# A change to a kernel

A Trainium2 kernel in raw Bass. Each change is traced through the code before it is run; then its result is given, and at the end why.

## The inputs

From the reference program:

~~~python
D_MODEL = 1024
BATCH = 1
SEQ = 128
DEPTH = 1
DEC_BATCH = 1
DEC_SEQ = 512
PAST_LEN = 256
GRID_W = 64
GLA_HEADS = 4
GLA_DK = 64
GLA_DV = 128
GLA_QK = GLA_HEADS * GLA_DK
GLA_V = GLA_HEADS * GLA_DV
GLA_LOWRANK = 16
GLA_GATE_NORM = 16.0
GLA_CHUNK = 64
NA_HEADS = 8
NA_HD = 64
NA_W = NA_HEADS * NA_HD
NA_WIN_ROWS = 8
NA_WIN_COLS = 16
D_FF = 2816
CONV_W = 3
EPS = 1e-6
Q_BLOCK = 128
IN_SIZES = (GLA_QK, GLA_QK, GLA_V, GLA_V, GLA_LOWRANK, GLA_LOWRANK, NA_W, NA_W, NA_W, D_MODEL, D_MODEL)
D_IN = sum(IN_SIZES)
kernel_name = 'hybrid_gla_natten_prefix_dit_step'
_drawn_inputs = setup_inputs
def setup_inputs(seed: int = 0) -> dict:
    key = jax.random.key(seed)
    ks = jax.random.split(key, 28)
    nrm = lambda kk, shape, s=1.0: jax.random.normal(kk, shape, jnp.float32) * s
    gain = lambda kk, shape: 1.0 + 0.02 * jax.random.normal(kk, shape, jnp.float32)
    L = DEPTH
    return {
        'x_prompt': nrm(ks[0], (BATCH, SEQ, D_MODEL)),
        'x_sample': nrm(ks[1], (DEC_BATCH, DEC_SEQ, D_MODEL)),
        'c': nrm(ks[2], (DEC_BATCH, D_MODEL)),
        'cache_na_k': nrm(ks[3], (DEC_BATCH, L, PAST_LEN, NA_HEADS, NA_HD)),
        'cache_na_v': nrm(ks[4], (DEC_BATCH, L, PAST_LEN, NA_HEADS, NA_HD)),
        'state_gla_fwd': nrm(ks[5], (DEC_BATCH, L, GLA_HEADS, GLA_DK, GLA_DV), 2.0),
        'state_gla_bwd': nrm(ks[6], (DEC_BATCH, L, GLA_HEADS, GLA_DK, GLA_DV), 2.0),
        'c_ctx': nrm(ks[7], (D_MODEL,)),
        'w_ada': nrm(ks[8], (L, D_MODEL, 6 * D_MODEL), 0.3 * D_MODEL ** -0.5),
        'b_ada': nrm(ks[9], (L, 6 * D_MODEL), 0.02),
        'g_norm_mix': gain(ks[10], (L, D_MODEL)),
        'w_in': nrm(ks[11], (L, D_MODEL, D_IN), D_MODEL ** -0.5),
        'w_alpha_fwd': nrm(ks[12], (L, GLA_LOWRANK, GLA_QK), GLA_LOWRANK ** -0.5),
        'b_alpha_fwd': nrm(ks[13], (L, GLA_QK), 0.1),
        'w_alpha_bwd': nrm(ks[14], (L, GLA_LOWRANK, GLA_QK), GLA_LOWRANK ** -0.5),
        'b_alpha_bwd': nrm(ks[15], (L, GLA_QK), 0.1),
        'g_gla_norm': gain(ks[16], (L, GLA_DV)),
        'g_q_norm': gain(ks[17], (L, NA_HD)),
        'g_k_norm': gain(ks[18], (L, NA_HD)),
        'rpb': nrm(ks[19], (L, NA_HEADS, 2 * NA_WIN_ROWS - 1, 2 * NA_WIN_COLS - 1), 0.1),
        'w_gla_o': nrm(ks[20], (L, GLA_V, D_MODEL), GLA_V ** -0.5),
        'w_na_o': nrm(ks[21], (L, NA_W, D_MODEL), NA_W ** -0.5),
        'w_out': nrm(ks[22], (L, D_MODEL, D_MODEL), D_MODEL ** -0.5),
        'g_norm_ffn': gain(ks[23], (L, D_MODEL)),
        'w_up': nrm(ks[24], (L, D_MODEL, 2 * D_FF), D_MODEL ** -0.5),
        'w_conv': nrm(ks[25], (L, CONV_W, 2 * D_FF), CONV_W ** -0.5),
        'b_conv': nrm(ks[26], (L, 2 * D_FF), 0.02),
        'w_down': nrm(ks[27], (L, D_FF, D_MODEL), D_FF ** -0.5),
    }
def setup_inputs(seed=0):
    import zlib
    import numpy as np
    out = dict(_drawn_inputs(seed))
    spreads = {}
    factors = {'cache_na_k': 8.0,
     'cache_na_v': 7.984,
     'state_gla_fwd': 8.0,
     'state_gla_bwd': 8.0,
     'g_gla_norm': 37.787,
     'g_q_norm': 8.0,
     'g_k_norm': 8.049,
     'rpb': 8.0,
     'w_na_o': 2.776,
     'g_norm_ffn': 8.0,
     'b_conv': 8.0}
    for name, (base, spread) in spreads.items():
        noise = np.random.default_rng([zlib.crc32(name.encode()), seed]).standard_normal(out[name].shape)
        drawn = base * np.exp(spread * noise) if base else spread * noise
        out[name] = __import__('jax').numpy.asarray(drawn.astype(out[name].dtype))
    for name, factor in factors.items():
        out[name] = (out[name] * factor).astype(out[name].dtype)
    return out
~~~

## The kernel

This version passes the check below. Parts that the changes do not touch are left out, as marked.

~~~python
from contextlib import ExitStack
import concourse.bass as bass
from concourse import mybir
P = 128
F32 = mybir.dt.float32
F32R = mybir.dt.float32r
U8 = mybir.dt.uint8
I32 = mybir.dt.int32
ACT = mybir.ActivationFunctionType
ALU = mybir.AluOpType
AX = mybir.AxisListType
D = 1024
NK = D // P
SAMPLE, CONTEXT = 512, 128
TOK = SAMPLE + CONTEXT
NT = TOK // P
HALF = TOK // 2
BANK = 512
PAST = 256
GH, DK, DV = 4, 64, 128
NH, HD = 8, 64
GRID_W, ROWS = 64, 8
GC = 16
WR, WC = 8, 16
D_FF = 2816
NF = D_FF // P
EPS = 1e-6
MASKED = -8e30
IN_Z = 1536
IN_NA, IN_MGLA, IN_MNA = 1568, 3104, 4128
C_Z = 0
C_GLA = 1
C_NA = C_GLA + 12
C_MG = C_NA + 12
C_POST = C_MG + 8
C_OUT = C_POST + 16
C_UP = C_OUT + 8
C_DOWN = C_UP + 2 * NF
DOWN_K = [8, 7, 7]
ADA_FIRST = 16
ADA_SLOTS = 6
ADA_HI = 4
ADA_LAG = 2
ADA_REST = 48 - ADA_FIRST
# ... lines 45 to 47 left out
KEYS = [(0, 2, 384), (0, 3, 0), (1, 3, 0), (2, 2, 640)]
N_LEVEL = 8
def hybrid_dit_step(nc, x_prompt, x_sample, c, cache_k, cache_v, state_f, state_b, c_ctx, w_ada, b_ada,
# ... lines 51 to 53 left out
    with ExitStack() as ctx:
        base = 16512
        def at(name, offset, shape, dt=F32):
            return nc.alloc_sbuf_tensor_at(name, [P] + list(shape), dt, offset=base + offset)
        def sem(name):
            return ctx.enter_context(nc.semaphore(name))
        ident = at("ident", 0, [P])
# ... lines 61 to 63 left out
        mod = at("mod", 3072, [48, 2])
        a1 = at("a1", 3456, [NK, 2])
        a2 = at("a2", 3456, [NK, 2])
# ... lines 67 to 70 left out
        RAW = 3712
# ... lines 72 to 74 left out
        H = RAW + 24576
        h_hi = at("h_hi", H, [NK, TOK], F32R)
        h_lo = at("h_lo", H + 20480, [NK, TOK], F32R)
        R = H + 40960
# ... lines 79 to 83 left out
        xT = at("xT", R + 107616, [NK, TOK])
        x_sq = at("x_sq", R + 87136, [2, TOK])
        rstd = at("rstd", R + 92256, [TOK])
        h_t = at("h_t", R + 94816, [TOK])
        h_f = at("h_f", R + 97376, [2, TOK])
        cond_sig = at("cond_sig", R + 102496, [2 * NK])
        cond = at("cond", R + 102560, [2, NK])
        rpb_rows = at("rpb_rows", R + 0, [NH, ROWS, 31])
# ... lines 92 to 105 left out
        Y = at("Y", R + 87040, [4, NT, P + 1])
        U = at("U", R + 97376, [12, TOK])
        A = at("A", R + 107616, [2, NT, 2, P])
        kt = at("kt", R + 97376, [2, NT, 256])
        S = at("S", R + 87040, [2, 4, 2, DV])
# ... lines 111 to 125 left out
        bias = at("bias", R + 88064, [2, 896])
# ... lines 127 to 146 left out
        zeros = at("zeros", R + 67584, [HALF])
        x2 = at("x2", R + 123008, [NK, TOK])
        rstd2 = at("rstd2", R + 0, [TOK])
        h2_t = at("h2_t", R + 2560, [TOK])
        h2_f = at("h2_f", R + 5120, [2, TOK])
        ua = at("ua", R + 0, [TOK + 3])
        ug = at("ug", R + 2592, [TOK + 3])
        ca = at("ca", R + 5184, [TOK + 1])
# ... lines 155 to 157 left out
        yT = at("yT", R + 0, [2, TOK])
        y_tok = at("y_tok", R + 5120, [2, NT, P])
        PJ = ctx.enter_context(nc.psum_tensor("PJ", [P, 4 * BANK], F32))
        PA = ctx.enter_context(nc.psum_tensor("PA", [P, 4 * BANK], F32))
        def halves(ps, pair):
            return ps[:, pair * 2 * BANK:(pair + 1) * 2 * BANK].rearrange("p (b n) -> p b n", b=2)[:, :, 0:HALF]
        def by_half(t):
            return t.rearrange("p (b n) -> p b n", b=2)
# ... lines 166 to 173 left out
        hi_done, lo_done, slot_freed = sem("hi_done"), sem("lo_done"), sem("slot_freed")
# ... lines 175 to 177 left out
        xt_ps, xt_cp, xt_sq, xt_st = sem("xt_ps"), sem("xt_cp"), sem("xt_sq"), sem("xt_st")
        kct_ps, kct_cp = sem("kct_ps"), sem("kct_cp")
        rows_set, mod_ps, mod_set, a1_set = sem("rows_set"), sem("mod_ps"), sem("mod_set"), sem("a1_set")
        rs_ln, rs_done = sem("rs_ln"), sem("rs_done")
        ht_set, hf_set, hhi_set, hlo_set = sem("ht_set"), sem("hf_set"), sem("hhi_set"), sem("hlo_set")
        bias8_set = sem("bias8_set")
        tile_ready, tile_freed = sem("tile_ready"), sem("tile_freed")
        la_ps, la_abs, la_exp, la_ln, la_min, la_sub, la_sum = (sem(n) for n in (
# ... lines 186 to 207 left out
        xc_in = [sem("xc_in0"), sem("xc_in1")]
        out_ps, xc_ps, xc_cp, x2_set, x2_sqd, x2_st, zero_set = (sem(n) for n in (
            "out_ps", "xc_ps", "xc_cp", "x2_set", "x2_sqd", "x2_st", "zero_set"))
        rs2_ln, rs2_done, h2t_set, h2f_set, h2hi_set, h2lo_set, pad_set = (sem(n) for n in (
            "rs2_ln", "rs2_done", "h2t_set", "h2f_set", "h2hi_set", "h2lo_set", "pad_set"))
        up_ps, ua_set, ug_set, ca_step, cg_step, silu_set, prod_set, acthi_set, actlo_set = (sem(n) for n in (
            "up_ps", "ua_set", "ug_set", "ca_step", "cg_step", "silu_set", "prod_set", "acthi_set", "actlo_set"))
        dn_ps, y_set, yt_ps, y_cp, y_stored = (sem(n) for n in ("dn_ps", "y_set", "yt_ps", "y_cp", "y_stored"))
        w_in_v = w_in[0].rearrange("(k p) n -> p k n", p=P)
        w_ada_v = w_ada[0].rearrange("(k p) n -> p k n", p=P)
        w_go_v = w_gla_o[0].rearrange("(k p) n -> p k n", p=P)
# ... lines 219 to 223 left out
        ys_v = y_sample[0].rearrange("(t p) d -> p t d", p=P)
# ... lines 225 to 227 left out
            def chunk(slot, n, src, col, free, k=8, src2=None):
                if free is not None:
                    sp.wait_ge(lo_done, free)
                    sp.sem_inc(slot_freed, 1)
                if src2 is None:
                    sp.dma_start(wraw[:, slot, 0:4, :], src[:, n:n + 4, bass.ds(col, P)]).then_inc(raw_in[slot], 16)
                    sp.dma_start(wraw[:, slot, 4:k, :], src[:, n + 4:n + k, bass.ds(col, P)]).then_inc(raw_in[slot], 16)
                else:
                    sp.dma_start(wraw[:, slot, 0:4, :], src[:, 0:4, bass.ds(col, P)]).then_inc(raw_in[slot], 16)
                    sp.dma_start(wraw[:, slot, 4:8, :], src2[:, 0:4, bass.ds(col, P)]).then_inc(raw_in[slot], 16)
            def ada_piece(at_, q):
                return w_ada_v[:, 2 * q:2 * q + 2, at_:at_ + 4 * P] if isinstance(at_, int) else \
                    w_ada_v[:, 2 * q:2 * q + 2, bass.ds(at_, 4 * P)]
# ... lines 241 to 262 left out
            def ada_rest_piece(a, at_):
                sp.dma_start(ada_rest[:, a, :, :], ada_piece(at_, a)).then_inc(ada2_in[a], 16)
# ... lines 265 to 296 left out
            def lo(slot, ready, k=8):
                pool.wait_ge(hi_done, ready)
                pool.tensor_tensor(wlo[:, slot, 0:k, :], wraw[:, slot, 0:k, :],
                                   whi[:, slot, 0:k, :].bitcast(F32), ALU.subtract).then_inc(lo_done, 1)
# ... lines 301 to 349 left out
        def _(pe):
            def project(slot, ready, hi, lo, ps, pair, k0=0, k1=8, w0=0, start=True, stop=True, done=None):
                if ready is not None:
                    pe.wait_ge(lo_done, ready)
                for k in range(k0, k1):
                    for b in range(2):
                        out = ps[:, (2 * pair + b) * BANK:(2 * pair + b) * BANK + HALF]
                        tok = slice(b * HALF, (b + 1) * HALF)
                        pe.matmul(out, whi[:, slot, w0 + k, :], hi(k)[:, tok], start=start and k == k0, stop=False)
                        pe.matmul(out, whi[:, slot, w0 + k, :], lo(k)[:, tok], start=False, stop=False)
                    for b in range(2):
                        out = ps[:, (2 * pair + b) * BANK:(2 * pair + b) * BANK + HALF]
                        tok = slice(b * HALF, (b + 1) * HALF)
                        mm = pe.matmul(out, wlo[:, slot, w0 + k, :], hi(k)[:, tok], start=False, stop=stop and k == k1 - 1)
                if done is not None:
                    mm.then_inc(done, 1)
# ... lines 366 to 372 left out
            def x_stats(f):
                pe.wait_ge(xt_sq, f + 1)
                for b in range(2):
                    mm = pe.matmul(PJ[:, b * BANK:b * BANK + HALF], ones[:, :], x_sq[:, f % 2, b * HALF:(b + 1) * HALF],
                                   start=f == 0, stop=f == NK - 1)
                mm.then_inc(xt_st, 1)
            def modulation(out, w_hi, w_lo, q):
                for k in range(2):
                    pe.matmul(out, cond4[:, 2 * q + k, :], w_hi[:, k, :], start=q == 0 and k == 0, stop=False)
                    mm = pe.matmul(out, cond4[:, 2 * q + k, :], w_lo[:, k, :], start=False, stop=q == 3 and k == 1)
                return mm
            for f in range(NK + ADA_LAG):
                if f < NK:
                    if f == 1:
                        pe.wait_ge(cvec_done, 1)
                    if f >= 2:
                        pe.wait_ge(xt_cp, f - 1)
                    for t in range(NT):
                        tr = pe.transpose(PA[:, (f % 2) * 1024 + t * P:(f % 2) * 1024 + (t + 1) * P],
                                          x_rows[:, t, f * P:(f + 1) * P], ident[:, :])
                    tr.then_inc(xt_ps, 1)
                if 1 <= f <= NK:
                    x_stats(f - 1)
                if f >= ADA_LAG:
                    if f == ADA_LAG:
                        pe.wait_ge(cond_done, 3)
                    for a in (2 * (f - ADA_LAG), 2 * (f - ADA_LAG) + 1):
                        pe.wait_ge(ada_lod, a + 1)
                        if a % 4 == 0 and a >= 8:
                            pe.wait_ge(rows_set, a // 4 - 1)
# ... lines 403 to 440 left out
            def next_bank():
                n = bank_seq[0]
                bank_seq[0] += 1
                if n >= 4:
                    pe.wait_ge(lv_cp, n - 3)
                return (n % 4) * BANK
            def v_rows():
                pe.wait_ge(tile_freed, 9)
                pe.wait_ge(la_abs, 4)
                pe.wait_ge(la_min, 4)
                for t in range(NT):
                    at_ = next_bank()
                    for f in range(4):
                        tr = pe.transpose(PA[:, at_ + f * P:at_ + (f + 1) * P], U[:, 4 + f, t * P:(t + 1) * P], ident[:, :])
                    tr.then_inc(vt_ps, 1)
            def level(n):
                w = n % 2
                pe.wait_ge(lv_set, n + 1)
                for r in range(2):
                    for t0 in (0, 2, 4):
                        at_ = next_bank()
                        for t in range(t0, min(t0 + 2, NT)):
                            for dt in range(2):
                                o = at_ + ((t - t0) * 2 + dt) * P
                                mm = pe.matmul(PA[:, o:o + P], lvl[64 * r:64 * r + 64, w, 2 + dt, t * P:(t + 1) * P],
                                               lvl[64 * r:64 * r + 64, w, dt, t * P:(t + 1) * P], start=True, stop=True)
                        mm.then_inc(lv_ps, 1)
            def key_rows():
                for d in range(2):
                    pe.wait_ge(lv_set, N_LEVEL + d + 1)
                    for t0 in (0, 2, 4):
                        at_ = next_bank()
                        for t in range(t0, min(t0 + 2, NT)):
                            for dt in range(2):
                                o = at_ + ((t - t0) * 2 + dt) * P
                                tr = pe.transpose(PA[:, o:o + P], lvl[:, d, 2 + dt, t * P:(t + 1) * P], ident[:, :])
                        tr.then_inc(kt_ps, 1)
# ... lines 478 to 612 left out
            def rest(j, pieces_):
                for a in pieces_:
                    pe.wait_ge(ada2_lod, j * 4 + (a + 1))
                    modulation(PA[0:4, 1024:1536], ada_rest_hi[:, a % 2], ada_rest_lo[:, a], a).then_inc(ada2_used, 1)
# ... lines 617 to 630 left out
                mm.then_inc(ada2_ps, 1)
            pe.wait_ge(mixlo_set, NK)
            pe.wait_ge(ada2_cp, NK)
            pe.wait_ge(zero_set, 2)
            for b in range(2):
                pe.matmul(PA[:, (2 + b) * BANK:(2 + b) * BANK + HALF], ones[:, :], zeros[:, :], start=True, stop=False)
            def x2_stats(slot, stop):
                for b in range(2):
                    mm = pe.matmul(PA[:, (2 + b) * BANK:(2 + b) * BANK + HALF], ones[:, :],
                                   x2_sq[:, slot, b * HALF:(b + 1) * HALF], start=False, stop=stop)
                mm.then_inc(x2_st, 1)
            mh = lambda k: mix_hi[:, k, :]
            ml = lambda k: mix_lo[:, k, :]
            with pe.Fori(0, 4) as i:
                for b in range(2):
                    if b == 0:
                        pe.wait_ge(x2_set, i * 2)
                    project((b + 1) % 2, i * 2 + (C_OUT + b + 1), mh, ml, PJ, b, done=out_ps)
                    pe.wait_ge(xc_in[b], i * 32 + 32)
                    pe.wait_ge(xc_cp, i * 2 + b)
# ... lines 651 to 654 left out
                    x2_stats((b + 1) % 2, False)
            pe.wait_ge(x2_sqd, NK)
            x2_stats(1, True)
            pe.wait_ge(h2lo_set, NK)
            with pe.Fori(0, NF) as j:
                pe.wait_ge(ua_set, j)
                project(1, j * 2 + (C_UP + 1), hh, hl, PJ, 0, done=up_ps)
                pe.wait_ge(ug_set, j)
                project(0, j * 2 + (C_UP + 2), hh, hl, PJ, 1, done=up_ps)
            pe.wait_ge(actlo_set, NF)
            with pe.Fori(0, 4) as i:
                for b in range(2):
                    pe.wait_ge(y_set, i * 2)
                    k0 = 0
                    for q in range(3):
                        n = 3 * b + q
                        project((n + 1) % 2, i * 6 + (C_DOWN + n + 1), lambda k, k0=k0: act_hi[:, k0 + k, :],
                                lambda k, k0=k0: act_lo[:, k0 + k, :], PJ, b, k1=DOWN_K[q],
                                start=q == 0, stop=q == 2, done=dn_ps)
                        k0 += DOWN_K[q]
                        if n == 3:
                            pe.wait_ge(y_set, i * 2 + 1)
                            pe.wait_ge(y_cp, i * 2)
                            for t in range(NT):
                                tr = pe.transpose(PA[:, t * P:(t + 1) * P], yT[:, 0, t * P:(t + 1) * P], ident[:, :])
                            tr.then_inc(yt_ps, 1)
                pe.wait_ge(y_set, i * 2 + 2)
                for t in range(NT):
                    tr = pe.transpose(PA[:, 1024 + t * P:1024 + (t + 1) * P], yT[:, 1, t * P:(t + 1) * P], ident[:, :])
                tr.then_inc(yt_ps, 1)
        def level_view(x, w):
            return lvl[:, x[0], 2 * x[1]:2 * x[1] + 2, :].rearrange("p d (t a b c) -> p (d t a) b c", t=NT, b=2, c=w)
        def y_view(d):
            return Y[:, 2 * d:2 * d + 2, :, :].rearrange("p d t n -> p (d t) n")
        @block.scalar
        def _(act):
            def on_constant():
                act.wait_ge(const_set, 4)
            def hi(slot, loaded):
                act.wait_ge(raw_in[slot], loaded * 32)
                act.activation(whi[:, slot, :, :], wraw[:, slot, :, :], ACT.Copy).then_inc(hi_done, 1)
            conv = w_conv[0].rearrange("t (r n) -> t r n", n=P)
            act.dma_start(vec_rows[V_C:V_C + 8, 1, :], c[0].rearrange("(r n) -> r n", n=P)).then_inc(cvec_in, 16)
            act.dma_start(vec_rows[V_CCTX:V_CCTX + 8, 1, :], c_ctx.rearrange("(r n) -> r n", n=P)).then_inc(cvec_in, 16)
            act.dma_start(pick[0:4, :], tables[0:4, 1280:1282]).then_inc(tab_in, 16)
# ... lines 700 to 707 left out
            act.activation(cond_sig[:, :], vec[:, 1, V_C:V_C + 16], ACT.Sigmoid).then_inc(cond_sg, 1)
            act.wait_ge(const_set, 4)
            for f in range(NK + ADA_LAG):
                if f < NK:
                    act.wait_ge(xt_cp, f + 1)
                    if f >= 2:
                        act.wait_ge(xt_st, f - 1)
                    act.activation(x_sq[:, f % 2, :], xT[:, f, :], ACT.Square).then_inc(xt_sq, 1)
                if f >= ADA_LAG:
                    for a in (2 * (f - ADA_LAG), 2 * (f - ADA_LAG) + 1):
                        act.wait_ge(ada_in[a % ADA_SLOTS], 16 * (a // ADA_SLOTS + 1))
                        if a >= ADA_HI:
                            act.wait_ge(ada_used, a - ADA_HI + 1)
                        act.activation(ada_hi[:, a % ADA_HI], ada_first[:, a % ADA_SLOTS], ACT.Copy).then_inc(ada_hid, 1)
            act.wait_ge(xt_st, NK)
            act.activation(by_half(rstd[:, :]), halves(PJ, 0), ACT.Ln, bias=eps[:, :], scale=1.0 / D).then_inc(rs_ln, 1)
            act.wait_ge(rs_ln, 1)
            act.activation(rstd[:, :], rstd[:, :], ACT.Exp, scale=-0.5).then_inc(rs_done, 1)
            act.wait_ge(kct_ps, 1)
            act.activation(kcT[:, :, :].rearrange("p a b -> p (a b)"), PA[:, 0:1024], ACT.Copy).then_inc(kct_cp, 1)
            act.wait_ge(rpb_moved, 16 * GC)
            act.dma_start(window[:, :], tables[:, 384:384 + 896]).then_inc(mask_in, 16)
            act.dma_start(level_mask[:, :, :].bitcast(I32), level_masks).then_inc(mask_in, 16)
            hi(0, 1)
            for k in range(NK):
                act.wait_ge(hf_set, k + 1)
                act.activation(h_hi[:, k, :], h_f[:, k % 2, :], ACT.Copy).then_inc(hhi_set, 1)
            hi(1, 1)
            act.wait_ge(bias8_set, 1)
            act.wait_ge(tile_ready, 1)
# ... lines 738 to 790 left out
            def gla_square(hd):
                act.activation(og_sq[:, hd % 2, :], oT[:, hd, :], ACT.Square).then_inc(og_sqd, 1)
# ... lines 793 to 854 left out
            def rest_hi(j, a):
                act.wait_ge(ada2_in[a], j * 16 + 16)
                act.wait_ge(ada2_used, j * 4 + max(a - 1, 0))
                act.activation(ada_rest_hi[:, a % 2], ada_rest[:, a], ACT.Copy).then_inc(ada2_hid, 1)
# ... lines 859 to 872 left out
            with act.Fori(0, 4) as i:
                for b in range(2):
# ... lines 875 to 877 left out
                    act.wait_ge(xc_ps, i * 2 + (b + 1))
                    act.activation(x2[:, bass.ds(i * 2 + b, 1), :], PA[:, 0:TOK].unsqueeze(1), ACT.Copy).then_inc(xc_cp, 1)
                    on_constant()
                    act.wait_ge(x2_set, i * 2 + (b + 1))
                    act.wait_ge(x2_st, i * 2 + b)
                    act.activation(x2_sq[:, b:b + 1, :], x2[:, bass.ds(i * 2 + b, 1), :], ACT.Square).then_inc(x2_sqd, 1)
            act.wait_ge(x2_st, NK + 1)
            act.activation(by_half(rstd2[:, :]), halves(PA, 1), ACT.Ln, bias=eps[:, :], scale=1.0 / D).then_inc(rs2_ln, 1)
            act.wait_ge(rs2_ln, 1)
            act.activation(rstd2[:, :], rstd2[:, :], ACT.Exp, scale=-0.5).then_inc(rs2_done, 1)
            for k in range(NK):
                act.wait_ge(h2f_set, k + 1)
                act.activation(h_hi[:, k, :], h2_f[:, k % 2, :], ACT.Copy).then_inc(h2hi_set, 1)
            act.wait_ge(pad_set, 2)
            with act.Fori(0, NF) as j:
                for b, (u, step, done) in enumerate(((ua, ca_step, ua_set), (ug, cg_step, ug_set))):
                    act.wait_ge(up_ps, j * 2 + (b + 1))
                    hi((b + 1) % 2, j + (30 + b))
                    act.wait_ge(step, j * 3)
# ... lines 897 to 904 left out
                act.activation(act_hi[:, bass.ds(j, 1), 0:SAMPLE], ca[:, 0:SAMPLE].unsqueeze(1), ACT.Copy)
                act.activation(act_hi[:, bass.ds(j, 1), SAMPLE:TOK], ca[:, SAMPLE + 1:TOK + 1].unsqueeze(1), ACT.Copy)\
                   .then_inc(acthi_set, 1)
            def down(i, last):
                for n in range(6):
                    act.wait_ge(dn_ps, i * 6 + (n + 1))
                    if not (last and n >= 4):
                        hi((n + 1) % 2, i * 3 + ((C_DOWN + 2 + n) // 2 + 1))
                    if n in (3, 5):
                        b = 0 if n == 3 else 1
                        act.wait_ge(yt_ps, i * 2 + (b + 1))
                        act.wait_ge(y_stored, i * 64)
                        act.activation(y_tok[:, b, :, :].rearrange("p t n -> p (t n)"), PA[:, b * 1024:b * 1024 + TOK],
                                       ACT.Copy).then_inc(y_cp, 1)
                        act.wait_ge(y_cp, i * 2 + (b + 1))
                        act.dma_start(ys_v[:, :, bass.ds(i * 256 + b * P, P)], y_tok[:, b, 0:4, :]).then_inc(y_stored, 16)
                        act.dma_start(y_prompt[0][:, bass.ds(i * 256 + b * P, P)], y_tok[:, b, 4, :]).then_inc(y_stored, 16)
            with act.Fori(0, 3) as i:
                down(i, False)
            down(3, True)
            act.wait_ge(y_stored, 16 * 16)
            act.wait_ge(ko_stored, 4 * 16)
            act.wait_ge(s_stored, 2 * 16)
            act.wait_ge(nv_stored, 16)
        @block.vector
        def _(dve):
            def bc(ap, shape):
                return ap.to_broadcast(shape)
            def on_constant():
                dve.wait_ge(const_set, 4)
# ... lines 935 to 949 left out
            def rows_out(g):
                dve.wait_ge(ada_used, 4 * g + 4)
                dve.tensor_copy(mod_rows[0:4, g, :], PJ[0:4, (2 + g % 2) * BANK:(3 + g % 2) * BANK]).then_inc(rows_set, 1)
            for f in range(NK + ADA_LAG):
# ... lines 954 to 956 left out
                if f >= ADA_LAG:
                    for a in (2 * (f - ADA_LAG), 2 * (f - ADA_LAG) + 1):
                        dve.wait_ge(ada_hid, a + 1)
                        dve.tensor_tensor(ada_lo[:, a % ADA_SLOTS], ada_first[:, a % ADA_SLOTS],
                                          ada_hi[:, a % ADA_HI].bitcast(F32), ALU.subtract).then_inc(ada_lod, 1)
                    if f - ADA_LAG >= 2 and (f - ADA_LAG) % 2 == 0:
                        rows_out((f - ADA_LAG) // 2 - 1)
            rows_out(3)
            dve.wait_ge(vec_ps, 3)
            dve.tensor_copy(vec[:, 0, 0:ROWS_0], PA[:, 1024:1024 + ROWS_0])
# ... lines 967 to 974 left out
            dve.wait_ge(a1_set, 1)
            dve.tensor_tensor(a1[:, :, :], a1[:, :, :], bc(vec[:, 0, V_GMIX:V_GMIX + NK].unsqueeze(2), [P, NK, 2]),
                              ALU.mult).then_inc(a1_set, 1)
            def modulated(src, rs, t, f, sc_, sh, t_set, f_set, hi_set, lo_set):
                def low(k):
                    dve.wait_ge(hi_set, k + 1)
                    dve.tensor_tensor(h_lo[:, k, :], f[:, k % 2, :], h_hi[:, k, :].bitcast(F32), ALU.subtract)\
                       .then_inc(lo_set, 1)
                for k in range(NK):
                    if k >= 1:
                        dve.wait_ge(f_set, k)
                    dve.tensor_tensor(t[:, :], src[:, k, :], rs[:, :], ALU.mult).then_inc(t_set, 1)
                    dve.wait_ge(t_set, k + 1)
                    if k >= 2:
                        dve.wait_ge(lo_set, k - 1)
                    dve.tensor_scalar(f[:, k % 2, 0:SAMPLE], t[:, 0:SAMPLE], sc_[:, k, 0:1], sh(k, 0), ALU.mult, ALU.add)
                    dve.tensor_scalar(f[:, k % 2, SAMPLE:TOK], t[:, SAMPLE:TOK], sc_[:, k, 1:2], sh(k, 1), ALU.mult, ALU.add)\
                       .then_inc(f_set, 1)
                    if k >= 1:
                        low(k - 1)
                low(NK - 1)
            dve.wait_ge(a1_set, 2)
            dve.wait_ge(rs_done, 1)
            modulated(xT, rstd, h_t, h_f, a1, lambda k, r: mod[:, k, r:r + 1], ht_set, hf_set, hhi_set, hlo_set)
            dve.memset(Y[:, :, :, 0:1], 0.0).then_inc(const_set, 1)
            for m in range(4):
                dve.wait_ge(la_abs, m + 1)
# ... lines 1002 to 1019 left out
            def copied(ins):
                ins.then_inc(lv_cp, 1)
                bank_seq[0] += 1
            def bank():
                return (bank_seq[0] % 4) * BANK
# ... lines 1025 to 1033 left out
                    def tokens(y, first):
                        return y[:, :, first:first + P].rearrange("p m (a b c) -> p m a b c", b=2, c=w)[:, :, :, 0, :]
                    def border(y):
                        v = y[:, :, w:w + P - w + 1:2 * w] if pairs > 1 else y[:, :, w:w + 1]
                        return v.unsqueeze(3).to_broadcast(sh)
                    q = lvl[:, b, 0:2, :].rearrange("p d (t a b c) -> p (d t) a b c", t=NT, b=2, c=w)
                    k = lvl[:, b, 2:4, :].rearrange("p d (t a b c) -> p (d t) a b c", t=NT, b=2, c=w)
                    def later(y, first):
                        if pairs == 1:
                            return y[:, :, first:first + w].unsqueeze(2)
                        return y[:, :, first - w:first - w + P].rearrange("p m (a b c) -> p m a b c", b=2, c=w)[:, :, :, 1, :]
# ... lines 1045 to 1058 left out
            def decayed(n):
                dve.wait_ge(lv_exp, n)
                dve.tensor_tensor(lvl[:, n % 2, :, :], lvl[:, n % 2, :, :], U[:, 0:4, :], ALU.mult).then_inc(lv_set, 1)
            def score_copy(n):
                for r in range(2):
                    for g, t0 in enumerate((0, 2, 4)):
                        nt = min(2, NT - t0)
                        dve.wait_ge(lv_ps, 6 * n + 3 * r + g + 1)
                        copied(dve.copy_predicated(
                            A[:, r, t0:t0 + nt, :, :].rearrange("p t d n -> p (t d) n"),
                            bc(level_mask[:, n, :].unsqueeze(1), [P, 2 * nt, P]),
                            PA[:, bank():bank() + nt * 256].rearrange("p (m n) -> p m n", n=P)))
# ... lines 1071 to 1107 left out
            def gla_low(hd):
                dve.wait_ge(og_hid, hd + 1)
                dve.tensor_tensor(og_lo[:, hd, :], oT[:, hd, :], og_hi[:, hd, :].bitcast(F32), ALU.subtract)\
                   .then_inc(og_lod, 1)
# ... lines 1112 to 1194 left out
            dve.tensor_tensor(a2[:, :, :], a2[:, :, :], bc(vec[:, 0, V_GFFN:V_GFFN + NK].unsqueeze(2), [P, NK, 2]),
                              ALU.mult).then_inc(mod_all, 1)
            dve.wait_ge(mod_all, 2)
            dve.memset(zeros[:, :], 0.0).then_inc(zero_set, 1)
            dve.memset(x2_sq[:, 1, :], 0.0).then_inc(zero_set, 1)
            def pieces(pair):
                o = pair * 2 * BANK
                return ((slice(0, HALF), PJ[:, o:o + HALF], 0),
                        (slice(HALF, SAMPLE), PJ[:, o + BANK:o + BANK + SAMPLE - HALF], 0),
                        (slice(SAMPLE, TOK), PJ[:, o + BANK + SAMPLE - HALF:o + BANK + HALF], 1))
            with dve.Fori(0, 4) as i:
                for b in range(2):
                    dve.wait_ge(xc_cp, i * 2 + (b + 1))
                    dve.wait_ge(out_ps, i * 2 + (b + 1))
                    for cols, ps, req in pieces(b):
                        x_ = x2[:, bass.ds(i * 2 + b, 1), cols]
                        ins = dve.scalar_tensor_tensor(
                            out=x_, in0=ps.unsqueeze(1),
                            scalar=mod[:, bass.ds(i * 2 + (2 * NK + b), 1), req:req + 1].rearrange("p a b -> p (a b)"),
                            in1=x_, op0=ALU.mult, op1=ALU.add)
                    ins.then_inc(x2_set, 1)
            dve.wait_ge(rs2_done, 1)
            modulated(x2, rstd2, h2_t, h2_f, a2, lambda k, r: mod[:, 3 * NK + k, r:r + 1], h2t_set, h2f_set, h2hi_set, h2lo_set)
            dve.wait_ge(h2lo_set, NK)
            dve.memset(ua[:, :], 0.0).then_inc(pad_set, 1)
            dve.memset(ug[:, :], 0.0).then_inc(pad_set, 1)
            n = TOK + 1
            def tap(s, col):
                return vec[:, s, bass.ds(col, 1)]
# ... lines 1224 to 1255 left out
_INS = ["x_prompt", "x_sample", "c", "cache_na_k", "cache_na_v", "state_gla_fwd", "state_gla_bwd", "c_ctx", "w_ada",
        "b_ada", "g_norm_mix", "w_in", "w_alpha_fwd", "b_alpha_fwd", "w_alpha_bwd", "b_alpha_bwd", "g_gla_norm",
        "g_q_norm", "g_k_norm", "rpb", "w_gla_o", "w_na_o", "w_out", "g_norm_ffn", "w_up", "w_conv", "b_conv", "w_down"]
_OUTS = [(1, CONTEXT, D), (1, SAMPLE, D), (1, 1, CONTEXT, NH, HD), (1, 1, CONTEXT, NH, HD),
# ... lines 1260 to 1268 left out
    col = p % GC
    for at_, first, group, offsets in ((384, 1, None, (-1, 0, 1)), (768, 0, 0, (0, 1)), (1024, 3, 3, (-1, 0))):
# ... lines 1271 to 1282 left out
def kernel(**inputs):
# ... lines 1284 to 1289 left out
    def add(name, a):
        arrays[f"in_{name}_dram"] = a
        args.append(nc.dram_tensor(f"in_{name}_dram", a.shape, _mybir.dt.from_np(a.dtype), kind="ExternalInput").ap())
# ... lines 1293 to 1296 left out
    for i, shape in enumerate(_OUTS):
        args.append(nc.dram_tensor(f"out_{i}_dram", shape, F32, kind="ExternalOutput").ap())
# ... lines 1299 to 1302 left out
~~~

## The check

Each version is built for the chip and then run in the instruction-level simulator with its race detector on. The run must end, and the outputs must be finite and agree with the reference within bounds. A version can fail by a data race, a semaphore race, a deadlock, NaN or inf, wrong values, a read of memory that it has not written, or a refusal by the build. The simulator fills memory that was never written with NaN and refuses most reads of bytes that still belong to an earlier tile.

## Change 1, to the kernel above

~~~diff
--- before.py
+++ after.py
@@ -84,8 +84,7 @@
         xT = at("xT", R + 107616, [NK, TOK])
         x_sq = at("x_sq", R + 87136, [2, TOK])
         rstd = at("rstd", R + 92256, [TOK])
-        h_t = at("h_t", R + 94816, [TOK])
-        h_f = at("h_f", R + 97376, [2, TOK])
+        h_t = at("h_t", R + 94816, [2, TOK])
         cond_sig = at("cond_sig", R + 102496, [2 * NK])
         cond = at("cond", R + 102560, [2, NK])
         rpb_rows = at("rpb_rows", R + 0, [NH, ROWS, 31])
@@ -147,8 +146,7 @@
         zeros = at("zeros", R + 67584, [HALF])
         x2 = at("x2", R + 123008, [NK, TOK])
         rstd2 = at("rstd2", R + 0, [TOK])
-        h2_t = at("h2_t", R + 2560, [TOK])
-        h2_f = at("h2_f", R + 5120, [2, TOK])
+        h2_t = at("h2_t", R + 2560, [2, TOK])
         ua = at("ua", R + 0, [TOK + 3])
         ug = at("ug", R + 2592, [TOK + 3])
         ca = at("ca", R + 5184, [TOK + 1])
@@ -179,7 +177,7 @@
         kct_ps, kct_cp = sem("kct_ps"), sem("kct_cp")
         rows_set, mod_ps, mod_set, a1_set = sem("rows_set"), sem("mod_ps"), sem("mod_set"), sem("a1_set")
         rs_ln, rs_done = sem("rs_ln"), sem("rs_done")
-        ht_set, hf_set, hhi_set, hlo_set = sem("ht_set"), sem("hf_set"), sem("hhi_set"), sem("hlo_set")
+        ht_set, hhi_set, hlo_set = sem("ht_set"), sem("hhi_set"), sem("hlo_set")
         bias8_set = sem("bias8_set")
         tile_ready, tile_freed = sem("tile_ready"), sem("tile_freed")
         la_ps, la_abs, la_exp, la_ln, la_min, la_sub, la_sum = (sem(n) for n in (
@@ -208,8 +206,8 @@
         xc_in = [sem("xc_in0"), sem("xc_in1")]
         out_ps, xc_ps, xc_cp, x2_set, x2_sqd, x2_st, zero_set = (sem(n) for n in (
             "out_ps", "xc_ps", "xc_cp", "x2_set", "x2_sqd", "x2_st", "zero_set"))
-        rs2_ln, rs2_done, h2t_set, h2f_set, h2hi_set, h2lo_set, pad_set = (sem(n) for n in (
-            "rs2_ln", "rs2_done", "h2t_set", "h2f_set", "h2hi_set", "h2lo_set", "pad_set"))
+        rs2_ln, rs2_done, h2t_set, h2hi_set, h2lo_set, pad_set = (sem(n) for n in (
+            "rs2_ln", "rs2_done", "h2t_set", "h2hi_set", "h2lo_set", "pad_set"))
         up_ps, ua_set, ug_set, ca_step, cg_step, silu_set, prod_set, acthi_set, actlo_set = (sem(n) for n in (
             "up_ps", "ua_set", "ug_set", "ca_step", "cg_step", "silu_set", "prod_set", "acthi_set", "actlo_set"))
         dn_ps, y_set, yt_ps, y_cp, y_stored = (sem(n) for n in ("dn_ps", "y_set", "yt_ps", "y_cp", "y_stored"))
@@ -381,7 +379,7 @@
                     pe.matmul(out, cond4[:, 2 * q + k, :], w_hi[:, k, :], start=q == 0 and k == 0, stop=False)
                     mm = pe.matmul(out, cond4[:, 2 * q + k, :], w_lo[:, k, :], start=False, stop=q == 3 and k == 1)
                 return mm
-            for f in range(NK + ADA_LAG):
+            for f in range(NK + ADA_LAG + 1):
                 if f < NK:
                     if f == 1:
                         pe.wait_ge(cvec_done, 1)
@@ -393,10 +391,10 @@
                     tr.then_inc(xt_ps, 1)
                 if 1 <= f <= NK:
                     x_stats(f - 1)
-                if f >= ADA_LAG:
-                    if f == ADA_LAG:
+                if f > ADA_LAG:
+                    if f == ADA_LAG + 1:
                         pe.wait_ge(cond_done, 3)
-                    for a in (2 * (f - ADA_LAG), 2 * (f - ADA_LAG) + 1):
+                    for a in (2 * (f - ADA_LAG) - 2, 2 * (f - ADA_LAG) - 1):
                         pe.wait_ge(ada_lod, a + 1)
                         if a % 4 == 0 and a >= 8:
                             pe.wait_ge(rows_set, a // 4 - 1)
@@ -631,7 +629,8 @@
                 mm.then_inc(ada2_ps, 1)
             pe.wait_ge(mixlo_set, NK)
             pe.wait_ge(ada2_cp, NK)
-            pe.wait_ge(zero_set, 2)
+            pe.wait_ge(zero_set, 1)
+            pe.wait_ge(x2_set, 1)
             for b in range(2):
                 pe.matmul(PA[:, (2 + b) * BANK:(2 + b) * BANK + HALF], ones[:, :], zeros[:, :], start=True, stop=False)
             def x2_stats(slot, stop):
@@ -643,8 +642,7 @@
             ml = lambda k: mix_lo[:, k, :]
             with pe.Fori(0, 4) as i:
                 for b in range(2):
-                    if b == 0:
-                        pe.wait_ge(x2_set, i * 2)
+                    pe.wait_ge(x2_set, i * 2 + b)
                     project((b + 1) % 2, i * 2 + (C_OUT + b + 1), mh, ml, PJ, b, done=out_ps)
                     pe.wait_ge(xc_in[b], i * 32 + 32)
                     pe.wait_ge(xc_cp, i * 2 + b)
@@ -655,33 +653,47 @@
                     x2_stats((b + 1) % 2, False)
             pe.wait_ge(x2_sqd, NK)
             x2_stats(1, True)
-            pe.wait_ge(h2lo_set, NK)
-            with pe.Fori(0, NF) as j:
-                pe.wait_ge(ua_set, j)
-                project(1, j * 2 + (C_UP + 1), hh, hl, PJ, 0, done=up_ps)
-                pe.wait_ge(ug_set, j)
-                project(0, j * 2 + (C_UP + 2), hh, hl, PJ, 1, done=up_ps)
-            pe.wait_ge(actlo_set, NF)
-            with pe.Fori(0, 4) as i:
-                for b in range(2):
-                    pe.wait_ge(y_set, i * 2)
+            pe.wait_ge(x2_set, NK + 1)
+            pe.wait_ge(lo_done, C_UP + 2)
+            for k in range(NK):
+                pe.wait_ge(h2lo_set, k + 1)
+                for b in range(2):
+                    project((b + 1) % 2, None, hh, hl, PJ, b, k0=k, k1=k + 1, start=k == 0, stop=k == NK - 1,
+                            done=up_ps if k == NK - 1 else None)
+            with pe.Fori(0, NF - 1) as j:
+                pe.wait_ge(ua_set, j + 1)
+                project(1, j * 2 + (C_UP + 3), hh, hl, PJ, 0, done=up_ps)
+                pe.wait_ge(ug_set, j + 1)
+                project(0, j * 2 + (C_UP + 4), hh, hl, PJ, 1, done=up_ps)
+            def out_rows(b, done, copied):
+                pe.wait_ge(y_set, done)
+                if copied is not None:
+                    pe.wait_ge(y_cp, copied)
+                for t in range(NT):
+                    tr = pe.transpose(PA[:, b * 1024 + t * P:b * 1024 + (t + 1) * P], yT[:, b, t * P:(t + 1) * P], ident[:, :])
+                tr.then_inc(yt_ps, 1)
+            def down_step(i, first):
+                for b in range(2):
                     k0 = 0
+                    if not first:
+                        pe.wait_ge(y_set, i * 2 + (b - 1))
                     for q in range(3):
                         n = 3 * b + q
+                        if q == 2:
+                            pe.wait_ge(actlo_set, NF)
                         project((n + 1) % 2, i * 6 + (C_DOWN + n + 1), lambda k, k0=k0: act_hi[:, k0 + k, :],
                                 lambda k, k0=k0: act_lo[:, k0 + k, :], PJ, b, k1=DOWN_K[q],
                                 start=q == 0, stop=q == 2, done=dn_ps)
                         k0 += DOWN_K[q]
                         if n == 3:
-                            pe.wait_ge(y_set, i * 2 + 1)
-                            pe.wait_ge(y_cp, i * 2)
-                            for t in range(NT):
-                                tr = pe.transpose(PA[:, t * P:(t + 1) * P], yT[:, 0, t * P:(t + 1) * P], ident[:, :])
-                            tr.then_inc(yt_ps, 1)
-                pe.wait_ge(y_set, i * 2 + 2)
-                for t in range(NT):
-                    tr = pe.transpose(PA[:, 1024 + t * P:1024 + (t + 1) * P], yT[:, 1, t * P:(t + 1) * P], ident[:, :])
-                tr.then_inc(yt_ps, 1)
+                            out_rows(0, i * 2 + 1, None if first else i * 2 - 1)
+                        if n == 0 and not first:
+                            out_rows(1, i * 2, i * 2 - 2)
+            pe.wait_ge(actlo_set, NF - 1)
+            down_step(0, True)
+            with pe.Fori(0, 3) as i:
+                down_step(i + 1, False)
+            out_rows(1, 8, 6)
         def level_view(x, w):
             return lvl[:, x[0], 2 * x[1]:2 * x[1] + 2, :].rearrange("p d (t a b c) -> p (d t a) b c", t=NT, b=2, c=w)
         def y_view(d):
@@ -693,6 +705,10 @@
             def hi(slot, loaded):
                 act.wait_ge(raw_in[slot], loaded * 32)
                 act.activation(whi[:, slot, :, :], wraw[:, slot, :, :], ACT.Copy).then_inc(hi_done, 1)
+            def shifted(k, t_set, t, shift, hi_set):
+                act.wait_ge(t_set, k + 1)
+                act.activation(h_hi[:, k, 0:SAMPLE], t[:, k % 2, 0:SAMPLE], ACT.Identity, bias=shift[:, 0:1])
+                act.activation(h_hi[:, k, SAMPLE:TOK], t[:, k % 2, SAMPLE:TOK], ACT.Identity, bias=shift[:, 1:2]).then_inc(hi_set, 1)
             conv = w_conv[0].rearrange("t (r n) -> t r n", n=P)
             act.dma_start(vec_rows[V_C:V_C + 8, 1, :], c[0].rearrange("(r n) -> r n", n=P)).then_inc(cvec_in, 16)
             act.dma_start(vec_rows[V_CCTX:V_CCTX + 8, 1, :], c_ctx.rearrange("(r n) -> r n", n=P)).then_inc(cvec_in, 16)
@@ -708,17 +724,17 @@
             act.activation(cond_sig[:, :], vec[:, 1, V_C:V_C + 16], ACT.Sigmoid).then_inc(cond_sg, 1)
             act.wait_ge(const_set, 4)
             for f in range(NK + ADA_LAG):
-                if f < NK:
-                    act.wait_ge(xt_cp, f + 1)
-                    if f >= 2:
-                        act.wait_ge(xt_st, f - 1)
-                    act.activation(x_sq[:, f % 2, :], xT[:, f, :], ACT.Square).then_inc(xt_sq, 1)
                 if f >= ADA_LAG:
                     for a in (2 * (f - ADA_LAG), 2 * (f - ADA_LAG) + 1):
                         act.wait_ge(ada_in[a % ADA_SLOTS], 16 * (a // ADA_SLOTS + 1))
                         if a >= ADA_HI:
                             act.wait_ge(ada_used, a - ADA_HI + 1)
                         act.activation(ada_hi[:, a % ADA_HI], ada_first[:, a % ADA_SLOTS], ACT.Copy).then_inc(ada_hid, 1)
+                if f < NK:
+                    act.wait_ge(xt_cp, f + 1)
+                    if f >= 2:
+                        act.wait_ge(xt_st, f - 1)
+                    act.activation(x_sq[:, f % 2, :], xT[:, f, :], ACT.Square).then_inc(xt_sq, 1)
             act.wait_ge(xt_st, NK)
             act.activation(by_half(rstd[:, :]), halves(PJ, 0), ACT.Ln, bias=eps[:, :], scale=1.0 / D).then_inc(rs_ln, 1)
             act.wait_ge(rs_ln, 1)
@@ -730,8 +746,7 @@
             act.dma_start(level_mask[:, :, :].bitcast(I32), level_masks).then_inc(mask_in, 16)
             hi(0, 1)
             for k in range(NK):
-                act.wait_ge(hf_set, k + 1)
-                act.activation(h_hi[:, k, :], h_f[:, k % 2, :], ACT.Copy).then_inc(hhi_set, 1)
+                shifted(k, ht_set, h_t, mod[:, k, :], hhi_set)
             hi(1, 1)
             act.wait_ge(bias8_set, 1)
             act.wait_ge(tile_ready, 1)
@@ -878,16 +893,15 @@
                     act.wait_ge(xc_ps, i * 2 + (b + 1))
                     act.activation(x2[:, bass.ds(i * 2 + b, 1), :], PA[:, 0:TOK].unsqueeze(1), ACT.Copy).then_inc(xc_cp, 1)
                     on_constant()
-                    act.wait_ge(x2_set, i * 2 + (b + 1))
                     act.wait_ge(x2_st, i * 2 + b)
+                    act.wait_ge(x2_set, i * 2 + (b + 2))
                     act.activation(x2_sq[:, b:b + 1, :], x2[:, bass.ds(i * 2 + b, 1), :], ACT.Square).then_inc(x2_sqd, 1)
             act.wait_ge(x2_st, NK + 1)
             act.activation(by_half(rstd2[:, :]), halves(PA, 1), ACT.Ln, bias=eps[:, :], scale=1.0 / D).then_inc(rs2_ln, 1)
             act.wait_ge(rs2_ln, 1)
             act.activation(rstd2[:, :], rstd2[:, :], ACT.Exp, scale=-0.5).then_inc(rs2_done, 1)
             for k in range(NK):
-                act.wait_ge(h2f_set, k + 1)
-                act.activation(h_hi[:, k, :], h2_f[:, k % 2, :], ACT.Copy).then_inc(h2hi_set, 1)
+                shifted(k, h2t_set, h2_t, mod[:, 3 * NK + k, :], h2hi_set)
             act.wait_ge(pad_set, 2)
             with act.Fori(0, NF) as j:
                 for b, (u, step, done) in enumerate(((ua, ca_step, ua_set), (ug, cg_step, ug_set))):
@@ -905,23 +919,32 @@
                 act.activation(act_hi[:, bass.ds(j, 1), 0:SAMPLE], ca[:, 0:SAMPLE].unsqueeze(1), ACT.Copy)
                 act.activation(act_hi[:, bass.ds(j, 1), SAMPLE:TOK], ca[:, SAMPLE + 1:TOK + 1].unsqueeze(1), ACT.Copy)\
                    .then_inc(acthi_set, 1)
-            def down(i, last):
+            def rows_out(b, n, stored):
+                act.wait_ge(yt_ps, n)
+                if stored is not None:
+                    act.wait_ge(y_stored, stored)
+                act.activation(y_tok[:, b, :, :].rearrange("p t n -> p (t n)"), PA[:, b * 1024:b * 1024 + TOK],
+                               ACT.Copy).then_inc(y_cp, 1)
+                act.wait_ge(y_cp, n)
+                col = (n - 1) * P
+                act.dma_start(ys_v[:, :, cols(col)], y_tok[:, b, 0:4, :]).then_inc(y_stored, 16)
+                act.dma_start(y_prompt[0][:, cols(col)], y_tok[:, b, 4, :]).then_inc(y_stored, 16)
+            def cols(col):
+                return slice(col, col + P) if isinstance(col, int) else bass.ds(col, P)
+            def down(i, first, last):
                 for n in range(6):
                     act.wait_ge(dn_ps, i * 6 + (n + 1))
                     if not (last and n >= 4):
                         hi((n + 1) % 2, i * 3 + ((C_DOWN + 2 + n) // 2 + 1))
-                    if n in (3, 5):
-                        b = 0 if n == 3 else 1
-                        act.wait_ge(yt_ps, i * 2 + (b + 1))
-                        act.wait_ge(y_stored, i * 64)
-                        act.activation(y_tok[:, b, :, :].rearrange("p t n -> p (t n)"), PA[:, b * 1024:b * 1024 + TOK],
-                                       ACT.Copy).then_inc(y_cp, 1)
-                        act.wait_ge(y_cp, i * 2 + (b + 1))
-                        act.dma_start(ys_v[:, :, bass.ds(i * 256 + b * P, P)], y_tok[:, b, 0:4, :]).then_inc(y_stored, 16)
-                        act.dma_start(y_prompt[0][:, bass.ds(i * 256 + b * P, P)], y_tok[:, b, 4, :]).then_inc(y_stored, 16)
-            with act.Fori(0, 3) as i:
-                down(i, False)
-            down(3, True)
+                    if n == 0 and not first:
+                        rows_out(1, i * 2, i * 64 - 64)
+                    if n == 3:
+                        rows_out(0, i * 2 + 1, None if first else i * 64 - 32)
+            down(0, True, False)
+            with act.Fori(0, 2) as i:
+                down(i + 1, False, False)
+            down(3, False, True)
+            rows_out(1, 8, 192)
             act.wait_ge(y_stored, 16 * 16)
             act.wait_ge(ko_stored, 4 * 16)
             act.wait_ge(s_stored, 2 * 16)
@@ -959,8 +982,8 @@
                         dve.wait_ge(ada_hid, a + 1)
                         dve.tensor_tensor(ada_lo[:, a % ADA_SLOTS], ada_first[:, a % ADA_SLOTS],
                                           ada_hi[:, a % ADA_HI].bitcast(F32), ALU.subtract).then_inc(ada_lod, 1)
-                    if f - ADA_LAG >= 2 and (f - ADA_LAG) % 2 == 0:
-                        rows_out((f - ADA_LAG) // 2 - 1)
+                    if f - ADA_LAG >= 3 and (f - ADA_LAG) % 2 == 1:
+                        rows_out((f - ADA_LAG - 3) // 2)
             rows_out(3)
             dve.wait_ge(vec_ps, 3)
             dve.tensor_copy(vec[:, 0, 0:ROWS_0], PA[:, 1024:1024 + ROWS_0])
@@ -975,27 +998,27 @@
             dve.wait_ge(a1_set, 1)
             dve.tensor_tensor(a1[:, :, :], a1[:, :, :], bc(vec[:, 0, V_GMIX:V_GMIX + NK].unsqueeze(2), [P, NK, 2]),
                               ALU.mult).then_inc(a1_set, 1)
-            def modulated(src, rs, t, f, sc_, sh, t_set, f_set, hi_set, lo_set):
+            def modulated(src, rs, t, sc_, sh, t_set, hi_set, lo_set):
                 def low(k):
                     dve.wait_ge(hi_set, k + 1)
-                    dve.tensor_tensor(h_lo[:, k, :], f[:, k % 2, :], h_hi[:, k, :].bitcast(F32), ALU.subtract)\
-                       .then_inc(lo_set, 1)
+                    for r, cols in enumerate((slice(0, SAMPLE), slice(SAMPLE, TOK))):
+                        ins = dve.scalar_tensor_tensor(out=h_lo[:, k, cols], in0=t[:, k % 2, cols], scalar=sh(k, r),
+                                                       in1=h_hi[:, k, cols].bitcast(F32), op0=ALU.add, op1=ALU.subtract)
+                    ins.then_inc(lo_set, 1)
                 for k in range(NK):
-                    if k >= 1:
-                        dve.wait_ge(f_set, k)
-                    dve.tensor_tensor(t[:, :], src[:, k, :], rs[:, :], ALU.mult).then_inc(t_set, 1)
-                    dve.wait_ge(t_set, k + 1)
                     if k >= 2:
                         dve.wait_ge(lo_set, k - 1)
-                    dve.tensor_scalar(f[:, k % 2, 0:SAMPLE], t[:, 0:SAMPLE], sc_[:, k, 0:1], sh(k, 0), ALU.mult, ALU.add)
-                    dve.tensor_scalar(f[:, k % 2, SAMPLE:TOK], t[:, SAMPLE:TOK], sc_[:, k, 1:2], sh(k, 1), ALU.mult, ALU.add)\
-                       .then_inc(f_set, 1)
+                    for r, cols in enumerate((slice(0, SAMPLE), slice(SAMPLE, TOK))):
+                        ins = dve.scalar_tensor_tensor(out=t[:, k % 2, cols], in0=src[:, k, cols], scalar=sc_[:, k, r:r + 1],
+                                                       in1=rs[:, cols], op0=ALU.mult, op1=ALU.mult)
+                    ins.then_inc(t_set, 1)
                     if k >= 1:
                         low(k - 1)
                 low(NK - 1)
             dve.wait_ge(a1_set, 2)
             dve.wait_ge(rs_done, 1)
-            modulated(xT, rstd, h_t, h_f, a1, lambda k, r: mod[:, k, r:r + 1], ht_set, hf_set, hhi_set, hlo_set)
+            modulated(xT, rstd, h_t, a1, lambda k, r: mod[:, k, r:r + 1], ht_set, hhi_set, hlo_set)
+            dve.wait_ge(hlo_set, NK)
             dve.memset(Y[:, :, :, 0:1], 0.0).then_inc(const_set, 1)
             for m in range(4):
                 dve.wait_ge(la_abs, m + 1)
@@ -1195,7 +1218,7 @@
             dve.tensor_tensor(a2[:, :, :], a2[:, :, :], bc(vec[:, 0, V_GFFN:V_GFFN + NK].unsqueeze(2), [P, NK, 2]),
                               ALU.mult).then_inc(mod_all, 1)
             dve.wait_ge(mod_all, 2)
-            dve.memset(zeros[:, :], 0.0).then_inc(zero_set, 1)
+            dve.memset(zeros[:, :], 0.0).then_inc(x2_set, 1)
             dve.memset(x2_sq[:, 1, :], 0.0).then_inc(zero_set, 1)
             def pieces(pair):
                 o = pair * 2 * BANK
@@ -1214,7 +1237,7 @@
                             in1=x_, op0=ALU.mult, op1=ALU.add)
                     ins.then_inc(x2_set, 1)
             dve.wait_ge(rs2_done, 1)
-            modulated(x2, rstd2, h2_t, h2_f, a2, lambda k, r: mod[:, 3 * NK + k, r:r + 1], h2t_set, h2f_set, h2hi_set, h2lo_set)
+            modulated(x2, rstd2, h2_t, a2, lambda k, r: mod[:, 3 * NK + k, r:r + 1], h2t_set, h2hi_set, h2lo_set)
             dve.wait_ge(h2lo_set, NK)
             dve.memset(ua[:, :], 0.0).then_inc(pad_set, 1)
             dve.memset(ug[:, :], 0.0).then_inc(pad_set, 1)
~~~

### Trace

1. Hunks in order.
- h_t and h2_t become [2, TOK]; h_f, h2_f, hf_set and h2f_set go.
- The PE ada loop gains a trip, with `a` shifted by one trip.
- zero_set drops to 1; x2_set gains the zeros increment.
- The out projection waits on x2_set for each b.
- The first up pair is interleaved over k into PJ banks 0-3.
- The up Fori has NF-1 trips.
- `down_step` and `out_rows` replace the down loop (yT, PA, yt_ps, y_cp).
- ACT gains `shifted`, swaps its ada and square order, shifts its x2_set wait, and gets `rows_out` with new y_stored thresholds.
- DVE moves `rows_out` later, rewrites `modulated`, and waits hlo_set before the Y memset.

2. Ada loop: is there a cycle?
- PE now runs f=0..10 and handles a=2f-6, 2f-5 for f=3..10, which covers 0..15.
- ACT at f=4 handles a=4,5 and waits ada_used 1,2. PE f=3 gives these after x_stats(2), which needs xt_sq 3 from ACT f=2.
- Middle trip: PE f=7, a=8 waits rows_set 1. DVE gives it at f=5 through rows_out(0), which needs ada_used 4 from PE f=4.
- PE f=9, a=12 waits rows_set 2. DVE f=7 gives it, needing ada_used 8 from PE f=6.
- Last: PE f=10 needs ada_lod 16 from DVE f=9, issued before rows_out(2) there. ACT f=9 needs ada_used 12 from PE f=8.
- Every edge points to an earlier trip. Slot reuse of ada_lo follows from ada_hid, which follows ada_used a-3. No cycle.

3. `modulated` and `shifted`.
- t(0) and t(1) fill the two slots. t(2) waits lo_set 1, so low(0) has read slot 0; low(0) itself waited hi_set 1, so ACT has read it as well.
- The last, low(7), waits hi_set 8.
- The [P,1] scalars and biases are SBUF columns of mod or a1/a2, legal for DVE and ACT. ACT reads mod only after t_set, which follows a1_set 2 or the a2 work.
- The low part is (t+shift)-hi, the residue of the same sum.

4. Buffer overlaps.
- h_t takes R+94816..99936, inside the old h_t plus h_f range. Y ends at R+97360, so it meets slot 0; the new `dve.wait_ge(hlo_set, NK)` orders its memset after low(7).
- h2_t takes R+2560..7680, inside the old range. ua ends at R+2572, and its memset waits h2lo_set NK.

5. x2_set offset.
- zeros brings it to 1 and the eight chunks to 9.
- PE at (i,b) rewrites PJ pair b, last used by chunk 2i+b-2; that chunk's completion gives 2i+b, the waited value.
- ACT waits 2i+b+2, which is chunk 2i+b. The x2_sq memset still gives zero_set 1. These agree.

6. Interleaved up pair.
- PE waits x2_set 9, so both PJ pairs are drained, then lo_done C_UP+2=59: chunks 57 (slot 1) and 58 (slot 0).
- Each bank starts once, at k=0. up_ps comes at k=7 for both pairs.
- Fori j=0 waits lo_done 60 and j=20 waits 100, matching chunks 59 and 99 in slot 1.

7. First down step: is PJ pair 0 free?
- The old wait `actlo_set, NF` is now NF-1=21 before n=0. n=0 writes pair 0 after lo_done C_DOWN+1=102.
- ACT's `hi` for chunk 101 is in trip j=21, b=0, before `act.wait_ge(step, j * 3)` and the code that fills ua. So lo_done 102 does not by itself show that ua's last read of pair 0 is over; ua_set 22 is not waited.
- The fill of ua, the actlo code and Pool's loop are left out, so an order from actlo 21 cannot be excluded. This is a probable bank race, not proved by printed lines.
- n=1 needs chunk 102, whose `hi` follows on ACT; n=3 comes after actlo_set 22.

8. y_set, yT and PA.
- Step i≥1 waits y_set 2i-1 (b=0) and 2i (b=1), the previous drains of those pairs.
- out_rows(0) at i=1 waits y_cp 1, chunk 0's copy; out_rows(1) at i=1 waits y_cp 0. The last waits y_set 8 and y_cp 6.
- yt_ps rises in chunk order, as ACT's n expects. No cycle.

9. y_stored: does each threshold name the right stores?
- Each chunk issues two DMAs, 32 in all, on one shared semaphore.
- down(0): rows_out(0,1,None) stores chunk 0. ACT at i=1, n=0: rows_out(1,2,0) stores chunk 1, so up to 64 is in flight.
- At i=1, n=3: rows_out(0,3,32) waits `y_stored` 32, then overwrites y_tok slot 0, which chunk 0's stores read.
- 32 can be reached by a mix of both chunks' increments while chunk 0 is still reading.

10. Is there an order that closes this?
- Both stores come from ACT. The Trainium skill's DMA page says completion is not FIFO per issuing engine, and that two DMAs in flight on one semaphore can pass a wait early. So issue order does not close it.
- Could an earlier wait have seen 32 with only chunk 0 issued? The wait before chunk 1 is for 0. None does.
- The old code waited i*64 at n=3 with exactly 64i issued; that full drain also covered the second wait of its trip. The new code has no such point.
- At i=2, rows_out(1,4,64) has 96 issued, and rows_out(0,5,96) has 128. The last, rows_out(1,8,192), has 224. Each needs only older stores but counts any.

11. Weighing.
- The store waits are ambiguous on every schedule: increments of different DMAs can meet them, first at threshold 32. A data race on y_tok would be its consequence.
- The PJ pair 0 hazard lies earlier in the program but depends on omitted lines.
- The other places hold. The forecast is a semaphore race on y_stored, with a data race on PJ as the main alternative.

Verdict before the run: it fails with a semaphore race (chance of passing: 10 in 100).

### Result

The version failed with a data race.

~~~text
PsumBankConflict: PSUM bank conflict (core 0): PE WRITE(PJ) and the earlier Activation READ(PJ) both use PSUM bank 0, partitions 0-31, and nothing orders them: the earlier instruction is Activation instruction #659 and engine PE is only synchronized with Activation instructions through #658.
Prior Instruction I-4266 : ACT Activation wait:S[ca_step]>=R[Activation_tmp_4263] out=[dt.float32@ua_135_set+1:[[643, 128], [1, 320]]] in=[dt.float32@PJ_set:[[2048, 128], [1, 320]], 0, 1, 0] func=ActivationFunctionType.Copy 
Current Instruction I-2994 :  PE Matmult wait:S[lo_done]>=102 out=[dt.float32@PJ_set:[[2048, 128], [1, 320]]] in=[dt.float32r@act_hi_139_set:[[14080, 128], [1, 320]], dt.float32r@whi_60_set+1024:[[2048, 128], [1, 128]]] start_tensor_calc=True stop_tensor_calc=False tile_size=(128, 128) tile_position=(0, 0) 
~~~

## Trying a fix

Step 7 found it: I-2994, waiting lo_done>=102, starts down n=0 in PJ bank 0, while Activation #659, I-4266, copies PJ into ua; PE knows only #658. `ua_set` 22 is missing. Steps 9 and 10 also require `y_stored` 64i, not 64i-32, before slot 0 is overwritten.

~~~diff
--- before.py
+++ after.py
@@ -691,4 +691,5 @@
                             out_rows(1, i * 2, i * 2 - 2)
             pe.wait_ge(actlo_set, NF - 1)
+            pe.wait_ge(ua_set, NF)
             down_step(0, True)
             with pe.Fori(0, 3) as i:
@@ -940,5 +941,5 @@
                         rows_out(1, i * 2, i * 64 - 64)
                     if n == 3:
-                        rows_out(0, i * 2 + 1, None if first else i * 64 - 32)
+                        rows_out(0, i * 2 + 1, None if first else i * 64)
             down(0, True, False)
             with act.Fori(0, 2) as i:
~~~

The PE now waits for the last ua copy, which needs no down matmul, so no cycle arises. Pair 1 follows actlo_set 22. At each rows_out(0) exactly 64i has been issued, so the wait drains both slots, and the following rows_out(1) threshold, 192 at the end included, is already met. Left-out lines, such as the place of the ua_set increment and the yT waits, leave some risk. Chance of passing: 85 in 100.

The patched version passed the check.

The run confirms both edits together; neither was tested alone, and the patched version was not run on a chip. It cures the bank fault: `ua_set` 22 holds back only the first down step, and the early start before `actlo_set` 22 remains. The 64i wait gives up an overlap: slot 0 now also waits for slot 1's latest stores. The line that raises `ua_set` is left out; the passing run bears out that it rises after the last read of PJ pair 0.

## Why change 1 failed

The deciding rule is the Trainium skill's PSUM page: engines must be kept apart per bank and quadrant by semaphores. The passing kernel did so with `pe.wait_ge(actlo_set, NF)` before any down matmul, because `act_hi` 21 is built after that trip's copies. Between up trips `ua_set` did it. The chip does not arbitrate and raises PSUM_COLLISION; a late copy would also read overwritten sums. A chip is exposed to harm; not run.

The trace in hindsight. Step 7 found the exact pair but left it as "a probable bank race, not proved by printed lines", since "an order from actlo 21 cannot be excluded". That doubt was fair, since the code that raises `actlo_set` is left out, but the printed lines leaned against such an order. The `acthi_set` increment stands at the end of ACT's trip j, one per trip. `acthi_set` 21 is therefore reached before trip 21, and nothing printed ties actlo 21 to a copy in trip 21; the message settles that it is not tied. The old `pe.wait_ge(ua_set, j)` before each rewrite of pair 0 showed which signal was missing.

Step 11 then ranked the `y_stored` ambiguity first, although the PJ write comes earlier in the program.

Step 2 is too wide where it says that every edge points to an earlier trip: DVE's `dve.wait_ge(ada_hid, a + 1)` names what ACT gives in the same trip, and ACT's `act.wait_ge(xt_cp, f + 1)` does the same towards DVE. Its conclusion of no cycle holds, because ACT's `ada_hid` work now stands before its `xt_cp` wait and needs only earlier trips.

The counts in steps 9 and 10 hold: `y_stored` 32 is awaited with 64 issued. The first run stopped earlier, so no run shows that fault. The patched version does not have it. At each `rows_out(0, ...)` after the first, 64i is awaited with 64i issued. The next `rows_out(1, ...)` names a count already reached, and the increments it does not count belong to stores issued after that full drain.

To carry over. When a wait before a reused PSUM bank is lowered or removed, list the accesses to that bank that it covered and check that a remaining wait still follows each of them. A semaphore incremented by an earlier instruction of the same trip does not.
